# A change to a kernel

A Trainium2 kernel in Tile. Each change is traced through the code before it is run; then its result is given, and at the end why.

## The inputs

From the reference program:

~~~python
D_MODEL = 2048
BATCH = 1
SEQ = 256
DEPTH = 1
ATTN_WIDTH = D_MODEL // 2
RWKV_WIDTH = D_MODEL - ATTN_WIDTH
ATTN_HEAD_DIM = 64
ATTN_HEADS = ATTN_WIDTH // (2 * ATTN_HEAD_DIM)
RWKV_HEAD_SIZE = 64
RWKV_HEADS = RWKV_WIDTH // RWKV_HEAD_SIZE
DECAY_LORA = 64
ICLR_LORA = 64
GATE_LORA = 160
D_FF = 5632
Q_BLOCK = 128
LN_EPS = 1e-5
ATTN_NORM_EPS = 1e-5
GN_EPS = 64e-5
ATTN_COLS = 3 * ATTN_WIDTH
RWKV_COLS = 3 * RWKV_WIDTH + DECAY_LORA + ICLR_LORA + GATE_LORA
IN_COLS = ATTN_COLS + RWKV_COLS
kernel_name = "hymba_diffattn_rwkv7_macaron_deepnorm"
~~~

The reference program's inputs, by name, type and shape:

~~~text
x: float32 [1, 256, 2048]
ffn1_w_gate: float32 [1, 2048, 5632]
ffn1_w_up: float32 [1, 2048, 5632]
ffn1_w_down: float32 [1, 5632, 2048]
ln1_g: float32 [1, 2048]
ln1_b: float32 [1, 2048]
w_in: float32 [1, 2048, 6432]
lambda_q1: float32 [1, 64]
lambda_k1: float32 [1, 64]
lambda_q2: float32 [1, 64]
lambda_k2: float32 [1, 64]
attn_norm_g: float32 [1, 128]
rwkv_mu: float32 [1, 3360]
rwkv_w0: float32 [1, 1024]
rwkv_w2: float32 [1, 64, 1024]
rwkv_a0: float32 [1, 1024]
rwkv_a2: float32 [1, 64, 1024]
rwkv_g2: float32 [1, 160, 1024]
rwkv_k_k: float32 [1, 1024]
rwkv_k_a: float32 [1, 1024]
rwkv_r_k: float32 [1, 16, 64]
rwkv_gn_g: float32 [1, 1024]
rwkv_gn_b: float32 [1, 1024]
w_out: float32 [1, 2048, 2048]
ln2_g: float32 [1, 2048]
ln2_b: float32 [1, 2048]
ffn2_w_gate: float32 [1, 2048, 5632]
ffn2_w_up: float32 [1, 2048, 5632]
ffn2_w_down: float32 [1, 5632, 2048]
ln3_g: float32 [1, 2048]
ln3_b: float32 [1, 2048]
~~~

## The kernel

This version passes the check below. Parts that the changes do not touch are left out, as marked.

~~~python
import math
from contextlib import ExitStack
import numpy as np
import concourse.bass as bass
import concourse.tile as tile
from concourse import mybir
from concourse.masks import make_identity
F32 = mybir.dt.float32
F32R = mybir.dt.float32r
AF = mybir.ActivationFunctionType
ALU = mybir.AluOpType
AX = mybir.AxisListType
P = 128
D = 2048
S = 256
DFF = 5632
NB = 512
AW = 1024
NH = 8
ALPHA = 2.0 ** 0.25
LN_EPS = 1e-5
ATTN_EPS = 1e-5
GN_EPS = 64e-5
LAMBDA_INIT = 0.8 - 0.6 * math.exp(-0.3 * 0)
LDEC = math.exp(-0.5)
SCALE = 64 ** -0.5
LAG = {"ffn": 4, "mix": 2}
NW = {"ffn": 7, "mix": 5}
NRAW = 3
BANKS = {"tr": ("at", 2), "sm": ("sm", 2), "pr": ("pr", 1), "at": ("at", 2)}
BG = 1.6
AT = 0.5
def build(tc, A, out):
    nc = tc.nc
    ctx = ExitStack()
    cp = ctx.enter_context(tc.tile_pool(name="cp", bufs=1))
    sp = ctx.enter_context(tc.tile_pool(name="sp", bufs=2))
    hp = ctx.enter_context(tc.tile_pool(name="hp", bufs=1))
    xp = ctx.enter_context(tc.tile_pool(name="xp", bufs=1))
    wp = ctx.enter_context(tc.tile_pool(name="wp", bufs=1))
    dp = ctx.enter_context(tc.tile_pool(name="dp", bufs=1, space=bass.MemoryType.DRAM))
    pa = ctx.enter_context(tc.tile_pool(name="pa", bufs=3, space=bass.MemoryType.PSUM))
    hp.tile([P, 4 * (S + 2)], F32, tag="H3", name="h3")
    HT = {"lw": "H0", "T1": "H1", "T2": "H2", "k": "H4"}
    uid = [0]
    def nm(s):
        uid[0] += 1
        return f"{s}_{uid[0]}"
    V, SC, G, T = nc.vector, nc.scalar, nc.gpsimd, nc.tensor
    ident = cp.tile([P, P], F32, tag="ident", name="ident")
    make_identity(nc, ident)
    neghalf = cp.tile([P, 1], F32, tag="neghalf", name="neghalf")
    V.memset(neghalf, -0.5)
    xs = [dp.tile([P, D], F32, tag=f"xs{t}", name=f"xs{t}") for t in range(2)]
    xT = {}
    tr_bank = []
    def transpose_split(src, tt, q, store, on_dve=False):
        tr = tr_bank[-1]()
        for j in range(4):
            T.transpose(tr[:, j, :], src[:, j * P:(j + 1) * P], ident)
        split(tr, store, tt, q, on_dve)
    def split(src, store, tt, q, on_dve=False):
        hi = xp.tile([P, 4, P], F32R, tag=f"xh{tt}{q}", name=nm("xh"))
        lo = xp.tile([P, 4, P], F32R, tag=f"xl{tt}{q}", name=nm("xl"))
        (V.tensor_copy if on_dve else SC.copy)(out=hi, in_=src)
        V.tensor_tensor(out=lo, in0=src, in1=hi.bitcast(F32), op=ALU.subtract)
        store[(tt, q)] = (hi, lo)
    def x_lhs(tt, k):
        hi, lo = xT[(tt, k // 4)]
        return hi[:, k % 4, :], lo[:, k % 4, :]
    class Stream:
        def __init__(self):
            self.pend = []
            self.acc = {}
            self.bg = []
            self.credit = {}
            self.hooks = {}
            self.step = 0
            self.slot = 0
        def phase(self, name, pool):
            assert not self.pend
            self.name, self.pool, self.slot = name, pool, 0
        def mm(self, st, tt):
            blk, ki, n, wh, wl = st
            if ki == 0:
                self.acc[tt] = pa.tile([P, NB], F32, tag="acc", name=nm("acc"))
            acc = self.acc[tt]
            ks, w = blk["ks"], blk["w"]
            last = len(ks) - 1
            for j in range(n):
                hi, lo = blk["lhs"](tt, ks[ki + j][1])
                a = acc[:, :w]
                T.matmul(a, hi, wh[:, j, :w], start=(ki + j == 0), stop=False)
                T.matmul(a, hi, wl[:, j, :w], start=False, stop=False)
                T.matmul(a, lo, wh[:, j, :w], start=False, stop=(ki + j == last))
            if ki + n > last:
                blk["done"](tt, acc)
        def block(self, src, c0, w, ks, lhs, done):
            blk = dict(ks=ks, w=w, lhs=lhs, done=done)
            for ki in range(0, len(ks), 2):
                for f in self.hooks.get(self.step, ()):
                    f()
                self.step += 1
                n = 2
                r0 = ks[ki][0]
                raw = wp.tile([P, n, NB], F32, tag="raw", name=nm("raw"), bufs=NRAW)
                pool = wp if self.slot < NW["mix"] else self.pool
                wh, wl = (pool.tile([P, n, NB], F32R, tag=f"{t}{self.slot}", name=nm(t)) for t in ("wh", "wl"))
                self.slot = (self.slot + 1) % NW[self.name]
                g = 1 if self.step == 1 else n
                for k in range(0, n, g):
                    c = slice(k, k + g)
                    nc.sync.dma_start(out=raw[:, c, :w], in_=src[(r0 + k) * P:(r0 + k + g) * P, c0:c0 + w].rearrange("(k p) n -> p k n", p=P))
                for k in range(0, n, g):
                    c = slice(k, k + g)
                    SC.copy(out=wh[:, c, :w], in_=raw[:, c, :w])
                    V.tensor_tensor(out=wl[:, c, :w], in0=raw[:, c, :w], in1=wh[:, c, :w].bitcast(F32), op=ALU.subtract)
                st = (blk, ki, n, wh, wl)
                self.mm(st, 0)
                self.pend.append(st)
                if len(self.pend) > max(0, min(LAG[self.name], self.step // 4 - 1)):
                    self.mm(self.pend.pop(0), 1)
                self.run_bg()
        def flush(self):
            while self.pend:
                self.mm(self.pend.pop(0), 1)
        def spawn(self, gen, rate):
            self.bg.append(gen)
            self.credit[gen] = [0.0, rate]
        def run_bg(self):
            for g in list(self.bg):
                c = self.credit[g]
                c[0] = min(c[0], 0.0) + c[1]
                while c[0] > 0 and g in self.bg:
                    try:
                        cost = next(g)
                    except StopIteration:
                        self.bg.remove(g)
                        break
                    if cost is None:
                        break
                    c[0] -= cost
        def advance(self, g):
            try:
                return next(g) is not None
            except StopIteration:
                self.bg.remove(g)
                return True
        def drain(self, gens):
            while any(g in self.bg for g in gens):
                if not any([self.advance(g) for g in gens if g in self.bg]):
                    assert any([self.advance(g) for g in self.bg if g not in gens])
    stream = Stream()
    KX = [(k, k) for k in range(16)]
    def ln_tail(tt, y, st, gt, bt, last):
        mv = sp.tile([P, 2], F32, tag="mv", name=nm("mv"))
        V.bn_aggr(out=mv, in_=st)
        ve = sp.tile([P, 1], F32, tag="ve", name=nm("ve"))
        V.tensor_scalar(out=ve, in0=mv[:, 1:2], scalar1=LN_EPS, scalar2=None, op0=ALU.add)
        rs = sp.tile([P, 1], F32, tag="rs", name=nm("rs"))
        G.tensor_tensor(out=rs, in0=ve, in1=neghalf, op=ALU.pow)
        for q in range(4):
            c = slice(q * NB, (q + 1) * NB)
            yq = y[q]
            V.scalar_tensor_tensor(out=yq, in0=yq, scalar=mv[:, 0:1], in1=gt[:, c], op0=ALU.subtract, op1=ALU.mult)
            V.scalar_tensor_tensor(out=yq, in0=yq, scalar=rs, in1=bt[:, c], op0=ALU.mult, op1=ALU.add)
            if last:
                nc.sync.dma_start(out=out[tt * P:(tt + 1) * P, c], in_=yq)
            else:
                transpose_split(yq, tt, q, xT)
                nc.scalar.dma_start(out=xs[tt][:, c], in_=yq)
    def load_gb(pool, g, b, tg, tb, after=None):
        gt = (hp if tg == "J1" else pool).tile([P, D], F32, tag=tg, name=nm("lng"))
        bt = pool.tile([P, D], F32, tag=tb, name=nm("lnb"))
        if after is not None:
            G.tensor_copy(out=gt[:, 0:1], in_=after)
            G.tensor_copy(out=bt[:, 0:1], in_=after)
        nc.gpsimd.dma_start(out=gt, in_=g.to_broadcast([P, D]))
        nc.gpsimd.dma_start(out=bt, in_=b.to_broadcast([P, D]))
        return gt, bt
    def ffn(fp, wg, wu, wd, lg, lb, res, last, extra=None):
        y = [fp.tile([P, D], F32, tag=f"y{t}", name=nm("y")) for t in range(2)]
        st = [sp.tile([P, 4, 6], F32, tag=f"st{t}", name=nm("st"), bufs=1) for t in range(2)]
        gb = []
        j0 = 0
        for half, nj in enumerate((6, 5)):
            hT = {}
            sg = {}
            def gate_done(tt, acc):
                s = fp.tile([P, NB], F32, tag="sg", name=nm("sg"), bufs=2)
                SC.activation(out=s, in_=acc, func=AF.Silu)
                sg[tt] = s
            def up_done(tt, acc, j):
                h = fp.tile([P, NB], F32, tag="h", name=nm("h"), bufs=2)
                V.scalar_tensor_tensor(out=h, in0=sg[tt], scalar=0.5, in1=acc, op0=ALU.mult, op1=ALU.mult)
                tr = tr_bank[-1]()
                for i in range(4):
                    T.transpose(tr[:, i, :], h[:, i * P:(i + 1) * P], ident)
                if j < 3:
                    if tt == 0:
                        hT[j] = hp.tile([P, 4, 4, P], F32R, tag=f"J{j}", name=nm("hh"))
                    hi, lo = hT[j][:, 2 * tt], hT[j][:, 2 * tt + 1]
                else:
                    n = 3 * tt + j - 3
                    o = 8 if n == 3 else 0
                    hl = hp.tile([P, o + 8 * P], F32R, tag=f"H{n}", name=nm("hh"))
                    hi, lo = [hl[:, o + c:o + c + NB].rearrange("p (a b) -> p a b", a=4) for c in (0, NB)]
                SC.copy(out=hi, in_=tr)
                V.tensor_tensor(out=lo, in0=tr, in1=hi.bitcast(F32), op=ALU.subtract)
                hT[(tt, j)] = (hi, lo)
            for j in range(nj):
                c0 = (j0 + j) * NB
                stream.block(wg, c0, NB, KX, x_lhs, gate_done)
                stream.block(wu, c0, NB, KX, x_lhs, lambda tt, acc, j=j: up_done(tt, acc, j))
            def h_lhs(tt, k, hT=hT):
                hi, lo = hT[(tt, k // 4)]
                return hi[:, k % 4, :], lo[:, k % 4, :]
            if half == 0 and extra is not None:
                extra(hT[(0, 0)][0][:, 0, 0:1].bitcast(F32))
            if half == 1:
                gb = load_gb(fp, lg, lb, "lng", "lnb", hT[(0, 0)][0][:, 0, 0:1].bitcast(F32))
            def down_done(tt, acc, n, half=half, hT=hT):
                c = slice(n * NB, (n + 1) * NB)
                if half == 0:
                    rc = fp.tile([P, NB], F32, tag="rc", name=nm("rc"), bufs=2)
                    G.tensor_copy(out=rc[:, 0:1], in_=hT[(0, 0)][0][:, 0, 0:1].bitcast(F32))
                    nc.scalar.dma_start(out=rc, in_=res[tt][:, c])
                    V.scalar_tensor_tensor(out=y[tt][:, c], in0=rc, scalar=ALPHA, in1=acc, op0=ALU.mult, op1=ALU.add)
                else:
                    V.tensor_tensor(out=y[tt][:, c], in0=y[tt][:, c], in1=acc, op=ALU.add)
                    V.bn_stats(out=st[tt][:, n, :], in_=y[tt][:, c])
                    if n == 3:
                        ln_tail(tt, [y[tt][:, i * NB:(i + 1) * NB] for i in range(4)], st[tt], gb[0], gb[1], last)
            for n in range(4):
                ks = [(j0 * 4 + k, k) for k in range(nj * 4)]
                stream.block(wd, n * NB, NB, ks, h_lhs, lambda tt, acc, n=n, f=down_done: f(tt, acc, n))
            j0 += nj
    def mixer_consts(fp, after):
        sc = sp.tile([P, 1], F32, tag="sc", name="sc", bufs=1)
        with tc.issue_after(G.tensor_copy(out=sc, in_=after).ins):
            return mixer_tables(fp)
    def mixer_tables(fp):
        c = {}
        vr = fp.tile([96, P], F32, tag="vr", name="vr")
        V.memset(vr, 0.0)
        def rows(r, ap):
            n = ap.shape[-1] // P
            nc.gpsimd.dma_start(out=vr[r:r + n, :], in_=ap.rearrange("(r c) -> r c", c=P))
        mu = A["rwkv_mu"][0]
        rows(0, mu[0:3072])
        for i, k in enumerate(("rwkv_w0", "rwkv_a0", "rwkv_k_k", "rwkv_k_a")):
            rows(24 + 8 * i, A[k][0])
        nc.gpsimd.dma_start(out=vr[56:64, :], in_=A["rwkv_r_k"][0].rearrange("(r e) n -> r (e n)", e=2))
        rows(64, A["rwkv_gn_g"][0])
        rows(72, A["rwkv_gn_b"][0])
        rows(80, mu[3072:3328])
        nc.gpsimd.dma_start(out=vr[82:83, 0:32], in_=mu[3328:3360].rearrange("(r c) -> r c", r=1))
        rows(83, A["attn_norm_g"][0])
        vt = tr_bank[-1]()
        T.transpose(vt[:, 0, :96], vr, ident[:96, :96])
        vB = cp.tile([P, 96], F32, tag="vB", name="vB")
        V.tensor_copy(out=vB, in_=vt[:, 0, :96])
        om = cp.tile([P, 83], F32, tag="om", name="om")
        V.tensor_scalar(out=om, in0=vB[:, 0:83], scalar1=-1.0, scalar2=1.0, op0=ALU.mult, op1=ALU.add)
        c["om"] = om
        ge = cp.tile([P, 1], F32, tag="ge", name="ge")
        V.memset(ge, GN_EPS)
        c["ge"] = ge
        ng = cp.tile([P, 1], F32, tag="ng", name="ng")
        V.tensor_scalar(out=ng, in0=vB[:, 83:84], scalar1=1.0 - LAMBDA_INIT, scalar2=None, op0=ALU.mult)
        for k in ("maskq", "bones", "dist", "smask"):
            a = A[k]
            c[k] = cp.tile(list(a.shape), F32, tag=k, name=k)
            nc.gpsimd.dma_start(out=c[k], in_=a)
        lq = fp.tile([P, 4, 64], F32, tag="lq", name="lq")
        for i, k in enumerate(("lambda_q1", "lambda_k1", "lambda_q2", "lambda_k2")):
            nc.gpsimd.dma_start(out=lq[:, i, :], in_=A[k].to_broadcast([P, 64]))
        lp = fp.tile([P, 2, 64], F32, tag="lp", name="lp")
        V.tensor_tensor(out=lp, in0=lq[:, 0:4:2, :], in1=lq[:, 1:4:2, :], op=ALU.mult)
        ls = cp.tile([P, 2], F32, tag="ls", name="ls")
        V.tensor_reduce(out=ls, in_=lp, axis=AX.X, op=ALU.add)
        c["ls"] = ls
        c["vB"], c["ng"] = vB, ng
        return c
    def mix(mp, pq, C):
        vB, om = C["vB"], C["om"]
        def bank(tag, shape=(P, NB)):
            return pq.tile(list(shape), F32, tag=BANKS[tag][0], name=nm(tag), bufs=BANKS[tag][1])
# ... lines 289 to 292 left out
        neglam = cp.tile([P, 1], F32, tag="neglam", name="neglam")
        le = cp.tile([P, 2], F32, tag="le", name="le")
        SC.activation(out=le, in_=C["ls"], func=AF.Exp)
        V.tensor_tensor(out=neglam, in0=le[:, 1:2], in1=le[:, 0:1], op=ALU.subtract)
        V.tensor_scalar(out=neglam, in0=neglam, scalar1=-LAMBDA_INIT, scalar2=None, op0=ALU.add)
        def chan_major(acc, tt, widths, dst):
            tot = sum(widths)
            tm = mp.tile([P, NB], F32, tag="tm", name=nm("tm"), bufs=2)
            SC.copy(out=tm[:, :tot], in_=acc[:, :tot])
            tr = bank("tr", (P, 4, P))
            o = 0
            for i, w in enumerate(widths):
                T.transpose(tr[:w, i, :], tm[:, o:o + w], ident)
                o += w
            dst(tr)
        def shift(praw, i, mi, dst, n=P):
            df = mp.tile([P, S], F32, tag="itmp", name=nm("df"))
            SC.activation(out=df[:n], in_=praw[:n, i, 0:S], func=AF.Copy, scale=vB[:n, mi:mi + 1])
            x1 = praw[:n, i, 1:S + 1]
            d = df[:n]
            if len(dst.shape) == 3:
                x1 = x1.rearrange("p (c t) -> p c t", c=4)
                d = d.rearrange("p (c t) -> p c t", c=4)
            V.scalar_tensor_tensor(out=dst, in0=x1, scalar=om[:n, mi:mi + 1], in1=d, op0=ALU.mult, op1=ALU.add)
        def lora_done(tt, acc):
            if tt == 0:
                pr = hp.tile([P, 4, S + 1], F32, tag="J1", name=nm("praw"))
                V.memset(pr[:, :, 0:1], 0.0)
                lora["raw"] = pr
            pr = lora["raw"]
            def dst(tr):
                c = slice(1 + tt * P, 1 + (tt + 1) * P)
                V.tensor_copy(out=pr[:, 0:2, c], in_=tr[:, 0:2, :])
                V.tensor_copy(out=pr[0:32, 2, c], in_=tr[0:32, 2, :])
            chan_major(acc, tt, [P, P, 32], dst)
            if tt == 1:
                tw = mp.tile([P, S], F32, tag="tw", name="tw")
                g1 = mp.tile([P, S], F32, tag="gs1", name="gs1")
                g2 = mp.tile([32, S], F32, tag="gs2", name="gs2")
# ... lines 332 to 340 left out
        qq = hp.tile([P, 2, 4, S], F32, tag="J2", name="qq")
        Qt = mp.tile([P, 16 * S], F32, tag="Q", name="Q")
        Q = Qt.rearrange("p (a c e t) -> p a c e t", a=4, c=4, e=2)
        class Group:
            def __init__(self, g):
                self.AR = (hp, mp)[g].tile([P, 4, 4, 2, 64], F32, tag=("J0", "ARd")[g], name=nm("AR"))
                self.BK = mp.tile([P, 4, 4, 3, 64], F32, tag=("BKc", "BKd")[g], name=nm("BK"))
                self.vp = mp.tile([P, 4, 64 + S], F32, tag=("vv", "vvd")[g], name=nm("vv"))
                self.vv = self.vp[:, :, 64:]
                V.memset(self.vp[:, :, 0:64], 0.0)
                self.al, self.rh = self.AR[:, :, :, 0, :], self.AR[:, :, :, 1, :]
                self.be, self.ka, self.av = (self.BK[:, :, :, i, :] for i in range(3))
                self.tl = hp.tile([P, 4, S], F32, tag=HT["T2"], name=nm("tl")) if g == 0 else mp.tile([P, 4, S], F32, tag="tl", name=nm("tl"))
                self.cum = hp.tile([P, 4, S], F32, tag=HT["T1"], name=nm("cum")) if g == 0 else qq[:, 1]
        def rwkv_start(g, prev=None):
            gr = Group(g)
            st = {"prev": prev, "group": gr}
            if prev is not None:
                prev["next"] = st
            st["gen"] = rwkv_group(g, st)
            stream.spawn(st["gen"], BG)
            return st
        def rwkv_cols(g, st):
            gr = st["group"]
            def done(tt, acc, i):
                if tt == 0:
                    pr = hp.tile([P, 4, S + 1], F32, tag="J1" if g == 0 and i == 2 else "H3", name=nm("praw"))
                    V.memset(pr[:, :, 0:1], 0.0)
                    st["raw"] = pr
                pr = st["raw"]
                chan_major(acc, tt, [P] * 4, lambda tr: SC.copy(out=pr[:, :, 1 + tt * P:1 + (tt + 1) * P], in_=tr))
                if tt == 1:
                    for p in range(4):
                        d = (gr.rh[:, p], gr.ka[:, p], gr.vv[:, p, :])[i]
                        shift(pr, p, 8 * i + 4 * g + p, d)
                    st["rkv"[i]] = True
                    if i == 2:
                        st["gen2"] = rwkv_values(g, st)
                        stream.spawn(st["gen2"], BG)
            for i in (1, 0, 2):
                stream.block(w_in, R0 + i * AW + g * NB, NB, KX, x_lhs, lambda tt, acc, i=i: done(tt, acc, i))
        def col(i, g, p):
            k = 24 + 8 * i + 4 * g + p
            return vB[:, k:k + 1]
        def v4(t):
            return t.rearrange("p a (c t) -> p a c t", c=4)
        def t4(tag):
            return hp.tile([P, 4, S], F32, tag=HT[tag], name=nm(tag))
        def merge(x):
            return x.rearrange("p a c t -> p (a c) t")
        def rwkv_values(g, st):
# ... lines 392 to 395 left out
            SV = hp.tile([P, 4, 4, 2, 64], F32, tag="J1", name=nm("SV"))
# ... lines 397 to 416 left out
        def rwkv_group(g, st):
# ... lines 418 to 468 left out
            PC = mp.tile([P, 4, 4], F32, tag="PC", name=nm("PC"), bufs=2)
# ... lines 470 to 493 left out
            dU = dp.tile([64, 32, 32], F32, tag="dU", name=nm("dU"))
            dY = dp.tile([64, 32, 32], F32, tag="dY", name=nm("dY"))
            dYT = dp.tile([32, 32, 32], F32, tag="dYT", name=nm("dYT"))
# ... lines 497 to 501 left out
            U = hp.tile([64, 32, 32], F32, tag=HT["T1"], name=nm("U"))
            nc.scalar.dma_start(out=U, in_=dU)
            Y = hp.tile([64, 32, 32], F32, tag=HT["T2"], name=nm("Y"))
# ... lines 505 to 507 left out
            for j in range(31, 0, -1):
                tmp = mp.tile([64, 256], F32, tag="Rs", name=nm("itmp"))
# ... lines 510 to 520 left out
            SV = st["SV"]
            TT = hp.tile([P, 16, 64], F32, tag=HT["lw"], name=nm("TT"))
# ... lines 523 to 525 left out
            YT = hp.tile([P, 16, 32], F32, tag=HT["T1"], name=nm("YT"))
            PT = hp.tile([P, 16, 32], F32, tag=HT["T2"], name=nm("PT"))
# ... lines 528 to 550 left out
            BT = [hp.tile([P, 8, 2, 64], F32, tag=HT[f"T{i + 1}"], name=nm("BT")) for i in range(2)]
# ... lines 552 to 563 left out
            for c in range(4):
# ... lines 565 to 569 left out
                Rs = mp.tile([P, 4, 64], F32, tag="Rs", name=nm("Rs"))
# ... lines 571 to 580 left out
                if c < 3:
# ... lines 582 to 585 left out
                    Sn = mp.tile([P, 4, 64], F32, tag="St", name=nm("St"), bufs=2)
# ... lines 587 to 613 left out
            gt = (hp, mp)[g].tile([P, 2, NB], F32, tag=("J0", "ARd")[g], name=nm("g2"))
# ... lines 615 to 646 left out
            o = (hp, mp)[g].tile([P, 4, S], F32, tag=("H3", "vvd")[g], name=nm("og"))
# ... lines 648 to 660 left out
        def attn_cols(g):
            st = {"q": qq[:, g],
                  "k": hp.tile([P, 4, S], F32, tag=HT["k"], name=nm("k"))}
            vj = hp.tile([P, 2, NB], F32, tag="H5", name=nm("v"))
            vt = [vj[:, t] for t in range(2)]
            st["v"] = vt
            def vdone(tt, acc):
                SC.copy(out=vt[tt], in_=acc)
            def qkdone(tt, acc, n):
                chan_major(acc, tt, [P] * 4, lambda tr: SC.copy(out=st[n][:, :, tt * P:(tt + 1) * P], in_=tr))
                if n == "q" and tt == 1:
                    st["left"] = 2
                    st["gens"] = [attn_heads(g, st, (i, i + 2)) for i in range(2)]
                    for x in st["gens"]:
                        stream.spawn(x, AT)
# ... lines 676 to 679 left out
        def attn_heads(g, st, heads):
            q, k, vt = st["q"], st["k"], st["v"]
            W = 3 * P
            spans = [slice(0, P), slice(P, W)]
            for h in heads:
                slope = 2.0 ** (-8.0 * (4 * g + h + 1) / NH)
                s = mp.tile([P, 2, W], F32, tag="s", name=nm("s"), bufs=2)
                mx = mp.tile([P, 2, 2], F32, tag="mx", name=nm("mx"), bufs=2)
                sm = mp.tile([P, 2, 2], F32, tag="ssum", name=nm("ssum"), bufs=2)
                rr = mp.tile([P, 2, 2], F32, tag="rr", name=nm("rr"), bufs=2)
# ... lines 690 to 707 left out
                for qb in range(2):
                    V.tensor_scalar(out=s[:, 0, spans[qb]], in0=s[:, 0, spans[qb]], scalar1=rr[:, qb, 0:1], scalar2=None, op0=ALU.mult)
                    V.scalar_tensor_tensor(out=s[:, 0, spans[qb]], in0=s[:, 1, spans[qb]], scalar=rr[:, qb, 1:2],
                                           in1=s[:, 0, spans[qb]], op0=ALU.mult, op1=ALU.add)
                yield 0.6
                tr = bank("at", (P, 4, P))
                for b in range(3):
                    T.transpose(tr[:, b, :], s[:, 0, b * P:(b + 1) * P], ident)
                pT = mp.tile([P, 3, P], F32, tag="pT", name=nm("pT"))
                SC.copy(out=pT, in_=tr[:, 0:3, :])
                yield 0.6
                po = bank("at", (P, 2, P))
                hc = slice(h * P, (h + 1) * P)
                T.matmul(po[:, 0, :], pT[:, 0, :], vt[0][:, hc], start=True, stop=True)
                T.matmul(po[:, 1, :], pT[:, 1, :], vt[0][:, hc], start=True, stop=False)
                T.matmul(po[:, 1, :], pT[:, 2, :], vt[1][:, hc], start=False, stop=True)
                ot = mp.tile([P, 2, P], F32, tag="ot", name=nm("ot"), bufs=2)
                ss = mp.tile([P, 2, 2], F32, tag="ss", name=nm("ss"), bufs=2)
                vr = mp.tile([P, 2, 2], F32, tag="vr", name=nm("vr"), bufs=2)
                fl = mp.tile([P, 2, 2], F32, tag="fl", name=nm("fl"), bufs=2)
                rs = mp.tile([P, 2, 2], F32, tag="ars", name=nm("ars"), bufs=2)
                for qb in range(2):
                    SC.activation(out=ot[:, qb, :], in_=po[:, qb, :], func=AF.Square, scale=2.0 ** -70, accum_out=ss[:, 1, qb:qb + 1])
                V.tensor_scalar(out=ot, in0=po, scalar1=1e18, scalar2=-1e18, op0=ALU.min, op1=ALU.max)
                for qb in range(2):
                    SC.activation(out=ot[:, qb, :], in_=ot[:, qb, :], func=AF.Square, accum_out=ss[:, 0, qb:qb + 1])
                yield 0.6
                V.tensor_scalar(out=vr[:, 0], in0=ss[:, 0], scalar1=1.0 / P, scalar2=ATTN_EPS, op0=ALU.mult, op1=ALU.add)
                V.tensor_scalar(out=vr[:, 1], in0=ss[:, 1], scalar1=1.0 / P, scalar2=1e-30, op0=ALU.mult, op1=ALU.max)
                G.tensor_tensor(out=rs, in0=vr, in1=neghalf[:, :, None].to_broadcast([P, 2, 2]), op=ALU.pow)
                V.tensor_scalar(out=fl[:, 0], in0=vr[:, 0], scalar1=1e30, scalar2=None, op0=ALU.is_le)
                V.tensor_scalar(out=fl[:, 1], in0=ss[:, 1], scalar1=2.0 ** -12, scalar2=2.0 ** -70, op0=ALU.is_lt, op1=ALU.mult)
                V.scalar_tensor_tensor(out=fl[:, 1], in0=vr[:, 0], scalar=1e30, in1=fl[:, 1], op0=ALU.is_gt, op1=ALU.mult)
                V.tensor_tensor(out=rs, in0=rs, in1=fl, op=ALU.mult)
                V.tensor_tensor(out=rs[:, 0], in0=rs[:, 0], in1=rs[:, 1], op=ALU.add)
                for qb in range(2):
                    V.tensor_scalar(out=ot[:, qb, :], in0=po[:, qb, :], scalar1=rs[:, 0, qb:qb + 1], scalar2=None, op0=ALU.mult)
                yield 0.6
                tr = bank("at", (P, 4, P))
                for qb in range(2):
                    T.transpose(tr[:, qb, :], ot[:, qb, :], ident)
                V.tensor_scalar(out=q[:, h, :], in0=tr[:, 0:2, :].rearrange("p a b -> p (a b)"), scalar1=C["ng"], scalar2=None, op0=ALU.mult)
                yield 0.6
            st["left"] -= 1
            if st["left"] == 0:
                res[g] = q
        def gens(*sts):
            return [g for st in sts for g in [st.get("gen"), st.get("gen2")] + st.get("gens", []) if g is not None]
        r1 = rwkv_start(0)
        rwkv_cols(0, r1)
        r2 = rwkv_start(1, r1)
        a1 = attn_cols(0)
        rwkv_cols(1, r2)
        stream.drain(gens(a1))
        a2 = attn_cols(1)
        stream.flush()
        oT = {}
        def ready(q):
            stream.drain(gens((a1, a2, r1, r2)[q]))
            for tt in range(2):
                split(res[q][:, :, tt * P:(tt + 1) * P], oT, tt, q)
        def o_lhs(tt, k):
            hi, lo = oT[(tt, k // 4)]
            return hi[:, k % 4, :], lo[:, k % 4, :]
        st = [sp.tile([P, 4, 6], F32, tag=f"st{t}", name=nm("st"), bufs=1) for t in range(2)]
        gb = []
        parts = [(0, 2), (1,), (3,)]
        rot = [0]
        def mix_bank():
            rot[0] += 1
            return bank(("sm", "at")[rot[0] % 2], (P, 4, P))
        tr_bank.append(mix_bank)
        def o_done(tt, acc, n, i):
            c = slice(n * NB, (n + 1) * NB)
            if i == 0:
                rc = mp.tile([P, NB], F32, tag="tm", name=nm("rc"), bufs=2)
                nc.scalar.dma_start(out=rc, in_=xs[tt][:, c])
                V.scalar_tensor_tensor(out=y[tt][n], in0=rc, scalar=ALPHA, in1=acc, op0=ALU.mult, op1=ALU.add)
            else:
                V.tensor_tensor(out=y[tt][n], in0=y[tt][n], in1=acc, op=ALU.add)
            if i == len(parts) - 1:
                V.bn_stats(out=st[tt][:, n, :], in_=y[tt][n])
                if n == 3:
                    ln_tail(tt, y[tt], st[tt], gb[0], gb[1], False)
        for i, qs in enumerate(parts):
            for q in qs:
                ready(q)
            if i == 0:
                yt = [hp.tile([P, 4, NB], F32, tag="J0", name=nm("y")), mp.tile([P, 4, NB], F32, tag="BKc", name=nm("y"))]
                y = [[yt[n // 2][:, 2 * (n % 2) + t, :] for n in range(4)] for t in range(2)]
            if 3 in qs:
                gb.extend(load_gb(mp, A["ln2_g"], A["ln2_b"], "J1", "Q"))
            ks = [(4 * q + j, 4 * q + j) for q in qs for j in range(4)]
            for n in range(4):
                stream.block(A["w_out"][0], n * NB, NB, ks, o_lhs, lambda tt, acc, n=n, i=i: o_done(tt, acc, n, i))
    def ffn_bank(pool):
        return lambda: pool.tile([P, 4, P], F32, tag="tr", name=nm("tr"))
    with tc.tile_pool(name="fp1", bufs=1) as fp, tc.tile_pool(name="pt1", bufs=4, space=bass.MemoryType.PSUM) as pt:
        tr_bank.append(ffn_bank(pt))
        stream.phase("ffn", fp)
        xc = [fp.tile([P, D], F32, tag=f"y{tt}", name=nm("xc")) for tt in range(2)]
        def load_x(tt, q):
            c = slice(q * NB, (q + 1) * NB)
            nc.sync.dma_start(out=xc[tt][:, c], in_=A["x"][0, tt * P:(tt + 1) * P, c])
            transpose_split(xc[tt][:, c], tt, q, xT, tt == 0 and q < 2)
        for q in range(4):
            stream.hooks[2 * q] = [lambda q=q, t=t: load_x(t, q) for t in range(2)]
        xr = [A["x"][0, t * P:(t + 1) * P, :] for t in range(2)]
        C = {}
        ffn(fp, A["ffn1_w_gate"][0], A["ffn1_w_up"][0], A["ffn1_w_down"][0], A["ln1_g"], A["ln1_b"], xr, False,
            lambda after: C.update(mixer_consts(fp, after)))
        stream.flush()
    with tc.tile_pool(name="mp", bufs=1) as mp, tc.tile_pool(name="pq", bufs=1, space=bass.MemoryType.PSUM) as pq:
        stream.phase("mix", mp)
        mix(mp, pq, C)
        stream.flush()
    with tc.tile_pool(name="fp2", bufs=1) as fp, tc.tile_pool(name="pt2", bufs=4, space=bass.MemoryType.PSUM) as pt:
        tr_bank.append(ffn_bank(pt))
        stream.phase("ffn", fp)
        ffn(fp, A["ffn2_w_gate"][0], A["ffn2_w_up"][0], A["ffn2_w_down"][0], A["ln3_g"], A["ln3_b"], xs, True)
        stream.flush()
    ctx.close()
_INS = ["x", "ffn1_w_gate", "ffn1_w_up", "ffn1_w_down", "ln1_g", "ln1_b", "w_in", "lambda_q1", "lambda_k1",
        "lambda_q2", "lambda_k2", "attn_norm_g", "rwkv_mu", "rwkv_w0", "rwkv_w2", "rwkv_a0", "rwkv_a2", "rwkv_g2",
        "rwkv_k_k", "rwkv_k_a", "rwkv_r_k", "rwkv_gn_g", "rwkv_gn_b", "w_out", "ln2_g", "ln2_b",
        "ffn2_w_gate", "ffn2_w_up", "ffn2_w_down", "ln3_g", "ln3_b"]
def constants():
    i = np.arange(P)
    s, t = i[:, None] % 64, i[None, :] % 64
    maskq = np.where(i[None, :] < 64, s < t, s <= t).astype(np.float32)
    bones = (i[:, None] // 64 == i[None, :] // 64).astype(np.float32)
    m = np.concatenate([np.arange(P), np.arange(S) - P])
    dist = (i[:, None] - m[None, :]).astype(np.float32)
    dist = np.where(dist >= 0, dist, np.float32(1e36)).astype(np.float32)
    smask = np.broadcast_to((np.arange(S) % 64 != 0).astype(np.float32), (P, S))
    return {"maskq": maskq, "bones": bones, "dist": dist, "smask": np.ascontiguousarray(smask)}
def kernel(**inputs):
    import concourse.bacc as bacc
    from concourse.bass_utils import run_bass_kernel_spmd
    nc = bacc.Bacc("TRN2", target_bir_lowering=False, num_devices=1, dynamic_dma_scratch_size=2048)
    arrays, args = {}, {}
    data = {n: inputs[n] for n in _INS}
    data.update(constants())
    for n, a in data.items():
        a = np.ascontiguousarray(a)
        arrays[f"in_{n}_dram"] = a
        args[n] = nc.dram_tensor(f"in_{n}_dram", a.shape, mybir.dt.from_np(a.dtype), kind="ExternalInput").ap()
    out = nc.dram_tensor("out_0_dram", (1, S, D), F32, kind="ExternalOutput").ap()
    with tile.TileContext(nc, schedule_with_timeline_sim=True) as tc:
        build(tc, args, out[0])
    r = run_bass_kernel_spmd(nc, [arrays], core_ids=[0])
    return r.results[0]["out_0_dram"]
~~~

## The check

Each version is built for the chip and then run in the instruction-level simulator with its race detector on. The run must end, and the outputs must be finite and agree with the reference within bounds. A version can fail by a data race, a semaphore race, a deadlock, NaN or inf, wrong values, a read of memory that it has not written, or a refusal by the build. The simulator fills memory that was never written with NaN and refuses most reads of bytes that still belong to an earlier tile. Tile gives a tile its slot at its first write; tiles of one tag take their slots in the order in which the code first writes them, while other ready work may be reordered; a deadlock over slots is found when the kernel is built.

## Change 1, to the kernel above

~~~diff
--- before.py
+++ after.py
@@ -24,9 +24,11 @@
 LAMBDA_INIT = 0.8 - 0.6 * math.exp(-0.3 * 0)
 LDEC = math.exp(-0.5)
 SCALE = 64 ** -0.5
-LAG = {"ffn": 4, "mix": 2}
-NW = {"ffn": 7, "mix": 5}
-NRAW = 3
+LAG = {"ffn": 1, "mix": 2}
+NW = {"ffn": 4, "mix": 5}
+NRAW = {"ffn": 8, "mix": 3}
+WIDE = {"ffn": 3, "mix": 2}
+NACC = {"ffn": 6, "mix": 3}
 BANKS = {"tr": ("at", 2), "sm": ("sm", 2), "pr": ("pr", 1), "at": ("at", 2)}
 BG = 1.6
 AT = 0.5
@@ -37,9 +39,8 @@
     sp = ctx.enter_context(tc.tile_pool(name="sp", bufs=2))
     hp = ctx.enter_context(tc.tile_pool(name="hp", bufs=1))
     xp = ctx.enter_context(tc.tile_pool(name="xp", bufs=1))
-    wp = ctx.enter_context(tc.tile_pool(name="wp", bufs=1))
     dp = ctx.enter_context(tc.tile_pool(name="dp", bufs=1, space=bass.MemoryType.DRAM))
-    pa = ctx.enter_context(tc.tile_pool(name="pa", bufs=3, space=bass.MemoryType.PSUM))
+    pa = ctx.enter_context(tc.tile_pool(name="pa", bufs=1, space=bass.MemoryType.PSUM))
     hp.tile([P, 4 * (S + 2)], F32, tag="H3", name="h3")
     HT = {"lw": "H0", "T1": "H1", "T2": "H2", "k": "H4"}
     uid = [0]
@@ -77,50 +78,98 @@
             self.hooks = {}
             self.step = 0
             self.slot = 0
-        def phase(self, name, pool):
+        def phase(self, name, pool, banks=None):
             assert not self.pend
-            self.name, self.pool, self.slot = name, pool, 0
+            self.name, self.pool, self.banks, self.slot, self.rot = name, pool, banks, 0, 0
+            self.wide = WIDE[name]
+        def bank(self):
+            i = self.rot
+            self.rot = (self.rot + 1) % NACC[self.name]
+            return (pa if i < 3 else self.banks).tile([P, NB], F32, tag=f"acc{i}", name=nm("acc"))
+        def load(self, src, r0, n, c0, w=NB, g=None):
+            raw = self.pool.tile([P, self.wide, NB], F32, tag="raw", name=nm("raw"), bufs=NRAW[self.name])
+            for k in range(0, n, g or n):
+                m = g or n
+                nc.sync.dma_start(out=raw[:, k:k + m, :w], in_=src[(r0 + k) * P:(r0 + k + m) * P, c0:c0 + w].rearrange("(k p) n -> p k n", p=P))
+            return raw
+        def halves(self, raw, n, w=NB, g=None):
+            wh, wl = (self.pool.tile([P, self.wide, NB], F32R, tag=f"{t}{self.slot}", name=nm(t)) for t in ("wh", "wl"))
+            self.slot = (self.slot + 1) % NW[self.name]
+            for k in range(0, n, g or n):
+                c = slice(k, k + (g or n))
+                SC.copy(out=wh[:, c, :w], in_=raw[:, c, :w])
+                V.tensor_tensor(out=wl[:, c, :w], in0=raw[:, c, :w], in1=wh[:, c, :w].bitcast(F32), op=ALU.subtract)
+            return wh, wl
+        def product(self, acc, lhs, n, wh, wl, first, last, w=NB):
+            a = acc[:, :w]
+            for j in range(n):
+                hi, lo = lhs(j)
+                T.matmul(a, hi, wh[:, j, :w], start=first and j == 0, stop=False, skip_group_check=True)
+                T.matmul(a, hi, wl[:, j, :w], start=False, stop=False, skip_group_check=True)
+                T.matmul(a, lo, wh[:, j, :w], start=False, stop=last and j == n - 1, skip_group_check=True)
         def mm(self, st, tt):
             blk, ki, n, wh, wl = st
+            ks = blk["ks"]
             if ki == 0:
-                self.acc[tt] = pa.tile([P, NB], F32, tag="acc", name=nm("acc"))
-            acc = self.acc[tt]
-            ks, w = blk["ks"], blk["w"]
-            last = len(ks) - 1
-            for j in range(n):
-                hi, lo = blk["lhs"](tt, ks[ki + j][1])
-                a = acc[:, :w]
-                T.matmul(a, hi, wh[:, j, :w], start=(ki + j == 0), stop=False)
-                T.matmul(a, hi, wl[:, j, :w], start=False, stop=False)
-                T.matmul(a, lo, wh[:, j, :w], start=False, stop=(ki + j == last))
-            if ki + n > last:
-                blk["done"](tt, acc)
-        def block(self, src, c0, w, ks, lhs, done):
+                self.acc[tt] = self.bank()
+            last = ki + n == len(ks)
+            self.product(self.acc[tt], lambda j: blk["lhs"](tt, ks[ki + j][1]), n, wh, wl, ki == 0, last, blk["w"])
+            if last:
+                blk["done"](tt, self.acc[tt])
+        def block(self, src, c0, w, ks, lhs, done, wide=None):
             blk = dict(ks=ks, w=w, lhs=lhs, done=done)
-            for ki in range(0, len(ks), 2):
+            wide = wide or self.wide
+            ki = 0
+            while ki < len(ks):
+                left = len(ks) - ki
+                n = wide if left % wide == 0 or left > 2 * wide else min(2, left)
                 for f in self.hooks.get(self.step, ()):
                     f()
                 self.step += 1
-                n = 2
-                r0 = ks[ki][0]
-                raw = wp.tile([P, n, NB], F32, tag="raw", name=nm("raw"), bufs=NRAW)
-                pool = wp if self.slot < NW["mix"] else self.pool
-                wh, wl = (pool.tile([P, n, NB], F32R, tag=f"{t}{self.slot}", name=nm(t)) for t in ("wh", "wl"))
-                self.slot = (self.slot + 1) % NW[self.name]
-                g = 1 if self.step == 1 else n
-                for k in range(0, n, g):
-                    c = slice(k, k + g)
-                    nc.sync.dma_start(out=raw[:, c, :w], in_=src[(r0 + k) * P:(r0 + k + g) * P, c0:c0 + w].rearrange("(k p) n -> p k n", p=P))
-                for k in range(0, n, g):
-                    c = slice(k, k + g)
-                    SC.copy(out=wh[:, c, :w], in_=raw[:, c, :w])
-                    V.tensor_tensor(out=wl[:, c, :w], in0=raw[:, c, :w], in1=wh[:, c, :w].bitcast(F32), op=ALU.subtract)
-                st = (blk, ki, n, wh, wl)
+                g = 1 if self.step == 1 else None
+                raw = self.load(src, ks[ki][0], n, c0, w, g)
+                st = (blk, ki, n) + self.halves(raw, n, w, g)
                 self.mm(st, 0)
                 self.pend.append(st)
                 if len(self.pend) > max(0, min(LAG[self.name], self.step // 4 - 1)):
                     self.mm(self.pend.pop(0), 1)
                 self.run_bg()
+                ki += n
+        def two_blocks(self, srcs, c0, x, comb, done):
+            s0, s1 = srcs
+            a, z, u, w, v = (self.bank() for i in range(5))
+            A11, A12, A21, A22 = ((lambda j, t=t, k=k: x(t, k + j)) for t in range(2) for k in (0, 3))
+            r11 = self.load(s0, 0, 3, c0)
+            self.product(a, A11, 3, *self.halves(r11, 3), True, False)
+            r12 = self.load(s1, 0, 3, c0)
+            V.tensor_tensor(out=r11, in0=r12, in1=r11, op=ALU.subtract)
+            self.product(z, comb(0), 3, *self.halves(r11, 3), True, True)
+            SC.copy(out=u, in_=a)
+            r22 = self.load(s1, 3, 3, c0)
+            V.tensor_tensor(out=r12, in0=r22, in1=r12, op=ALU.subtract)
+            V.tensor_tensor(out=r11, in0=r22, in1=r11, op=ALU.subtract)
+            self.product(u, comb(1), 3, *self.halves(r11, 3), False, False)
+            s5 = self.pool.tile([P, NB], F32, tag="s5", name=nm("s5"))
+            SC.copy(out=s5, in_=z)
+            SC.copy(out=w, in_=u)
+            r21 = self.load(s0, 3, 3, c0)
+            self.product(a, A12, 3, *self.halves(r21, 3), False, False)
+            V.tensor_tensor(out=u, in0=u, in1=s5, op=ALU.add)
+            self.product(w, comb(2), 3, *self.halves(r12, 3), False, False)
+            V.tensor_tensor(out=v, in0=w, in1=s5, op=ALU.add)
+            self.product(u, comb(3), 3, *self.halves(r22, 3), False, False)
+            V.tensor_tensor(out=r11, in0=r21, in1=r11, op=ALU.subtract)
+            rest = [(6, 3), (9, 3), (12, 2), (14, 2)]
+            for i, (src, banks) in enumerate(((s0, (a, w)), (s1, (u, v)))):
+                for k, n in rest:
+                    raw = self.load(src, k, n, c0)
+                    h = self.halves(raw, n)
+                    for t in range(2):
+                        if i == 0 and k == 6 and t == 1:
+                            self.product(w, A22, 3, *self.halves(r11, 3), False, False)
+                        self.product(banks[t], lambda j: x(t, k + j), n, *h, False, k == 14)
+                        if k == 14:
+                            done(i, t, banks[t])
         def flush(self):
             while self.pend:
                 self.mm(self.pend.pop(0), 1)
@@ -162,27 +211,48 @@
         for q in range(4):
             c = slice(q * NB, (q + 1) * NB)
             yq = y[q]
-            V.scalar_tensor_tensor(out=yq, in0=yq, scalar=mv[:, 0:1], in1=gt[:, c], op0=ALU.subtract, op1=ALU.mult)
-            V.scalar_tensor_tensor(out=yq, in0=yq, scalar=rs, in1=bt[:, c], op0=ALU.mult, op1=ALU.add)
+            V.scalar_tensor_tensor(out=yq, in0=yq, scalar=mv[:, 0:1], in1=gt[q], op0=ALU.subtract, op1=ALU.mult)
+            V.scalar_tensor_tensor(out=yq, in0=yq, scalar=rs, in1=bt[q], op0=ALU.mult, op1=ALU.add)
             if last:
                 nc.sync.dma_start(out=out[tt * P:(tt + 1) * P, c], in_=yq)
             else:
                 transpose_split(yq, tt, q, xT)
                 nc.scalar.dma_start(out=xs[tt][:, c], in_=yq)
-    def load_gb(pool, g, b, tg, tb, after=None):
-        gt = (hp if tg == "J1" else pool).tile([P, D], F32, tag=tg, name=nm("lng"))
+    def load_gb(pool, g, b, tg, tb):
+        gt = hp.tile([P, D], F32, tag=tg, name=nm("lng"))
         bt = pool.tile([P, D], F32, tag=tb, name=nm("lnb"))
-        if after is not None:
-            G.tensor_copy(out=gt[:, 0:1], in_=after)
-            G.tensor_copy(out=bt[:, 0:1], in_=after)
         nc.gpsimd.dma_start(out=gt, in_=g.to_broadcast([P, D]))
         nc.gpsimd.dma_start(out=bt, in_=b.to_broadcast([P, D]))
-        return gt, bt
+        return [[t[:, q * NB:(q + 1) * NB] for q in range(4)] for t in (gt, bt)]
+    def load_gb_over_x(g, b):
+        gb = [[], []]
+        for q in range(4):
+            for i, (t, a) in enumerate((("xh", g), ("xl", b))):
+                o = xp.tile([P, NB], F32, tag=f"{t}1{q}", name=nm("lngb"))
+                nc.gpsimd.dma_start(out=o, in_=a[:, q * NB:(q + 1) * NB].to_broadcast([P, NB]))
+                gb[i].append(o)
+        return gb
     def ffn(fp, wg, wu, wd, lg, lb, res, last, extra=None):
         y = [fp.tile([P, D], F32, tag=f"y{t}", name=nm("y")) for t in range(2)]
         st = [sp.tile([P, 4, 6], F32, tag=f"st{t}", name=nm("st"), bufs=1) for t in range(2)]
         gb = []
         j0 = 0
+        def combinations():
+            raws = [fp.tile([P, 2, 6, P], F32, tag="raw", name=nm("xs"), bufs=NRAW["ffn"]) for i in range(2)]
+            xr, sr = raws[0], raws[1].rearrange("p a b c -> p (a b) c").rearrange("p (s k) c -> p s k c", s=4)
+            for t in range(2):
+                for q, n in ((0, 4), (1, 2)):
+                    hi, lo = xT[(t, q)]
+                    V.tensor_tensor(out=xr[:, t, 4 * q:4 * q + n], in0=hi[:, :n].bitcast(F32), in1=lo[:, :n].bitcast(F32), op=ALU.add)
+            x11, x12, x21, x22 = (xr[:, t, 3 * i:3 * i + 3] for t in range(2) for i in range(2))
+            V.tensor_tensor(out=sr[:, 0], in0=x21, in1=x22, op=ALU.add)
+            V.tensor_tensor(out=sr[:, 1], in0=sr[:, 0], in1=x11, op=ALU.subtract)
+            V.tensor_tensor(out=sr[:, 2], in0=x11, in1=x21, op=ALU.subtract)
+            V.tensor_tensor(out=sr[:, 3], in0=x12, in1=sr[:, 1], op=ALU.subtract)
+            sh, sl = (fp.tile([P, 4, 3, P], F32R, tag=t, name=nm(t)) for t in ("xsh", "xsl"))
+            SC.copy(out=sh, in_=sr)
+            V.tensor_tensor(out=sl, in0=sr, in1=sh.bitcast(F32), op=ALU.subtract)
+            return lambda i: lambda j: (sh[:, i, j, :], sl[:, i, j, :])
         for half, nj in enumerate((6, 5)):
             hT = {}
             sg = {}
@@ -210,19 +280,24 @@
                 hT[(tt, j)] = (hi, lo)
             for j in range(nj):
                 c0 = (j0 + j) * NB
-                stream.block(wg, c0, NB, KX, x_lhs, gate_done)
-                stream.block(wu, c0, NB, KX, x_lhs, lambda tt, acc, j=j: up_done(tt, acc, j))
+                if j0 + j == 0:
+                    stream.block(wg, c0, NB, KX, x_lhs, gate_done, 2)
+                    comb = combinations()
+                    stream.block(wu, c0, NB, KX, x_lhs, lambda tt, acc, j=j: up_done(tt, acc, j))
+                    stream.flush()
+                else:
+                    stream.two_blocks((wg, wu), c0, x_lhs, comb, lambda i, tt, acc, j=j: up_done(tt, acc, j) if i else gate_done(tt, acc))
             def h_lhs(tt, k, hT=hT):
                 hi, lo = hT[(tt, k // 4)]
                 return hi[:, k % 4, :], lo[:, k % 4, :]
             if half == 0 and extra is not None:
                 extra(hT[(0, 0)][0][:, 0, 0:1].bitcast(F32))
             if half == 1:
-                gb = load_gb(fp, lg, lb, "lng", "lnb", hT[(0, 0)][0][:, 0, 0:1].bitcast(F32))
+                gb = load_gb_over_x(lg, lb)
             def down_done(tt, acc, n, half=half, hT=hT):
                 c = slice(n * NB, (n + 1) * NB)
                 if half == 0:
-                    rc = fp.tile([P, NB], F32, tag="rc", name=nm("rc"), bufs=2)
+                    rc = fp.tile([P, NB], F32, tag="sg", name=nm("rc"), bufs=2)
                     G.tensor_copy(out=rc[:, 0:1], in_=hT[(0, 0)][0][:, 0, 0:1].bitcast(F32))
                     nc.scalar.dma_start(out=rc, in_=res[tt][:, c])
                     V.scalar_tensor_tensor(out=y[tt][:, c], in0=rc, scalar=ALPHA, in1=acc, op0=ALU.mult, op1=ALU.add)
@@ -801,10 +876,10 @@
             for n in range(4):
                 stream.block(A["w_out"][0], n * NB, NB, ks, o_lhs, lambda tt, acc, n=n, i=i: o_done(tt, acc, n, i))
     def ffn_bank(pool):
-        return lambda: pool.tile([P, 4, P], F32, tag="tr", name=nm("tr"))
-    with tc.tile_pool(name="fp1", bufs=1) as fp, tc.tile_pool(name="pt1", bufs=4, space=bass.MemoryType.PSUM) as pt:
+        return lambda: pool.tile([P, 4, P], F32, tag="tr", name=nm("tr"), bufs=2)
+    with tc.tile_pool(name="fp1", bufs=1, reuse_waits="tile") as fp, tc.tile_pool(name="pt1", bufs=1, space=bass.MemoryType.PSUM, reuse_waits="tile") as pt:
         tr_bank.append(ffn_bank(pt))
-        stream.phase("ffn", fp)
+        stream.phase("ffn", fp, pt)
         xc = [fp.tile([P, D], F32, tag=f"y{tt}", name=nm("xc")) for tt in range(2)]
         def load_x(tt, q):
             c = slice(q * NB, (q + 1) * NB)
@@ -817,13 +892,13 @@
         ffn(fp, A["ffn1_w_gate"][0], A["ffn1_w_up"][0], A["ffn1_w_down"][0], A["ln1_g"], A["ln1_b"], xr, False,
             lambda after: C.update(mixer_consts(fp, after)))
         stream.flush()
-    with tc.tile_pool(name="mp", bufs=1) as mp, tc.tile_pool(name="pq", bufs=1, space=bass.MemoryType.PSUM) as pq:
+    with tc.tile_pool(name="mp", bufs=1, reuse_waits="tile") as mp, tc.tile_pool(name="pq", bufs=1, space=bass.MemoryType.PSUM, reuse_waits="tile") as pq:
         stream.phase("mix", mp)
         mix(mp, pq, C)
         stream.flush()
-    with tc.tile_pool(name="fp2", bufs=1) as fp, tc.tile_pool(name="pt2", bufs=4, space=bass.MemoryType.PSUM) as pt:
+    with tc.tile_pool(name="fp2", bufs=1, reuse_waits="tile") as fp, tc.tile_pool(name="pt2", bufs=1, space=bass.MemoryType.PSUM, reuse_waits="tile") as pt:
         tr_bank.append(ffn_bank(pt))
-        stream.phase("ffn", fp)
+        stream.phase("ffn", fp, pt)
         ffn(fp, A["ffn2_w_gate"][0], A["ffn2_w_up"][0], A["ffn2_w_down"][0], A["ln3_g"], A["ln3_b"], xs, True)
         stream.flush()
     ctx.close()
~~~

### Trace

1. The diff, in order.
 - Constants: `LAG["ffn"]` 4→1, `NW["ffn"]` 7→4. `NRAW` becomes per phase (8/3). `WIDE` and `NACC` are new.
 - Pool `wp` goes, so raw/wh/wl move to the phase pool. `pa` gets tags acc0..acc2, one buffer each.
 - `Stream`: `bank()` rotates acc0..acc5. `load`, `halves`, `product` and a variable-width `block` are added.
 - `two_blocks`: a seven-product scheme on five banks, tag `s5`, raw tiles rewritten in place.
 - `ln_tail` takes g/b as lists. `load_gb_over_x` writes xp tags `xh1q`/`xl1q`.
 - `ffn`: `combinations` (two raw tiles, `xsh`, `xsl`). Gate/up goes through `two_blocks` except at j0+j==0. `rc` moves to tag `sg`.
 - Phase pools get `reuse_waits="tile"`, and the PSUM tag `tr` gets 2 buffers.

2. Is the algebra right? P1 = A11·B11 goes to `a`. r11 becomes T1 = B12−B11 and z = S1·T1 = P5. Then r12 becomes T3 = B22−B12, and r11 becomes T2 = B22−T1. u = P1+P6; w copies u before s5 is added, then gains P7. v = w+P5. u = P1+P6+P5+P3. r11 = B21−T2 = −T4, so w gains −P4. `sr` holds S1, S2 = S1−A11, S3 = A11−A21, S4 = A12−S2, in the order that comb(0..3) uses. Both column blocks of both row tiles come out right over k 0..5, and `rest` adds 6..15.

3. Do matmuls with `start=False` add onto u, w and v, which ScalarE or VectorE has seeded? The Trainium skill's PSUM page says such writes leave the written-bits alone, so the bits must already be set. First use in ffn1: the wg block took banks 0 and 1, wu took 2 and 3, so rot=4. Hence a=4, z=5, u=0, w=1, v=2. Banks 0, 1, 2 were written over all 512 columns by matmuls in those blocks. Next call: a=3, z=4, u=5, w=0, v=1, and bank 5 was written as z. In ffn2, rot restarts at 0 and the same opening blocks write 0..3. The seeds are therefore added to.

4. Operand rules: `V.tensor_tensor(out=v, in0=w, in1=s5...)` has one PSUM input, and s5 is in SBUF. `SC.copy(out=u, in_=a)` stays fp32. PSUM banks in ffn: 3 (pa) + 3 + 2 = 8; mix: 3 + at 2 + sm 2 + pr 1 = 8. Legal.

5. Space in ffn1, bytes per partition. fp: raw 8×6144=49152, wh/wl 8×6144=49152, xsh+xsl 12288, s5 2048, y 16384, sg 4096, h 4096, vr 512, lq 1024, lp 512 = 139264. hp: 3×8192 + 5×4096 + 4128 = 49184. xp: 16×2048 = 32768. cp's printed tags come to about 5024 with 32-byte padding, and sp to 416. The sum is 226656. Against 229376 less the kernel's 2048 scratch, of which about 227,200 can be used, about 500 remain. Left-out lines could add a small tile, so the printed lines show a fit and no more.

6. Width loop: 16 gives 3,3,3,3,2,2; 24 gives eight 3s; 20 gives 3,3,3,3,3,2,3. `wide=2` on the first block gives eight steps, so the hooks at 0, 2, 4, 6 load each x quarter before k=4q. `combinations` reads quarters 0 and 1 after that block. Each read has its writer.

7. Which pending work crosses into `two_blocks`? `block` pops only on `if len(self.pend) > max(0, min(LAG...))`, which is 1 here, so one entry always remains at the end of a block. For j0+j==0 the code calls `stream.flush()` before any `two_blocks`. After half 0's four down blocks nothing flushes: `j0 += nj` follows, and half 1 begins with j0+j=6, so it goes straight to `two_blocks`, which never touches `pend`. The last step of down n=3 for tt=1 is left over. Its matmuls and `down_done(1, acc, 3)` are emitted only at the second step of half 1's first down block: the first step appends and then pops it. Correction: that pop is already in the first step, since the length becomes 2 there. Either way it comes after all five of half 1's `two_blocks` calls.

8. Which bank does it hold? Entering half 0's down blocks, rot = (4+25)%6 = 5. The tiles are n0: 5,0; n1: 1,2; n2: 3,4; n3: 5,0. So tt=1 of n=3 holds bank 0, and rot=1. Half 1, first call: a=1, z=2, u=3, w=4, v=5. Second call: a=0. Its first matmul needs acc0, one buffer, still owned by the pending accumulator until `down_done` reads it.

9. Can the scheduler run that later-emitted work early? The leftover matmuls depend only on half 0's hT, wh and wl, so they could be reordered forward. The reader of the accumulator is `V.scalar_tensor_tensor(out=y[tt][:, c], in0=rc, ..., in1=acc...)`, and rc is now `tag="sg"` with 2 buffers. Its first write, `G.tensor_copy(out=rc[:, 0:1]...)`, comes in code order after half 1's ten sg tiles from `gate_done`. Tiles of one tag are first written in code order, so rc waits for the sg tiles of the second call. Those are Silu of that call's bank `a`, which is bank 0. Bank 0 waits for the reader, the reader waits for rc, rc waits for sg, sg waits for bank 0. The cycle closes.

10. A second cycle crosses the same rc: its `G.tensor_copy` reads half 0's hT[(0,0)] in tag J0, so J0 is not released until rc is written. Half 1's `up_done` at j=0 must write J0 first; it too is stuck.

11. Remaining places. `load_gb_over_x` takes `xh1q`/`xl1q` after half 1's gate/up products have read them, and none later reads x; closed. In mix, width 2 with 3 raw and 5 slots keeps the old pattern, and `block` pops there.

12. Weighing: arithmetic, written-bits and operands hold, and space is tight yet fits on the printed lines. The cycle in step 9 does not depend on timing, because code order within tag `sg` and the single buffer of acc0 fix it. The forecast is a deadlock over slots, found while the kernel is being built in ffn1's second half.

Verdict before the run: it deadlocks (chance of passing: 4 in 100).

### Result

The version deadlocked.

~~~text
DeadlockException: Deadlock detected!
Tile lngb_755_4386 (needed by I-4387, InstDMACopy from kernel.py::232) is waiting for a slot of tag 'xh10' of pool 'xp' (bufs=1); all of that tag's slots are held by xh_11_110.
Tile lngb_756_4388 (needed by I-4389, InstDMACopy from kernel.py::232) is waiting for a slot of tag 'xl10' of pool 'xp' (bufs=1); all of that tag's slots are held by xl_12_111.
Tile lngb_757_4390 (needed by I-4391, InstDMACopy from kernel.py::232) is waiting for a slot of tag 'xh11' of pool 'xp' (bufs=1); all of that tag's slots are held by xh_25_171.
Tile lngb_758_4392 (needed by I-4393, InstDMACopy from kernel.py::232) is waiting for a slot of tag 'xl11' of pool 'xp' (bufs=1); all of that tag's slots are held by xl_26_172.
Tile lngb_759_4394 (needed by I-4395, InstDMACopy from kernel.py::232) is waiting for a slot of tag 'xh12' of pool 'xp' (bufs=1); all of that tag's slots are held by xh_37_227.
Tile lngb_760_4396 (needed by I-4397, InstDMACopy from kernel.py::232) is waiting for a slot of tag 'xl12' of pool 'xp' (bufs=1); all of that tag's slots are held by xl_38_228.
Tile lngb_761_4398 (needed by I-4399, InstDMACopy from kernel.py::232) is waiting for a slot of tag 'xh13' of pool 'xp' (bufs=1); all of that tag's slots are held by xh_49_283.
Tile lngb_762_4400 (needed by I-4401, InstDMACopy from kernel.py::232) is waiting for a slot of tag 'xl13' of pool 'xp' (bufs=1); all of that tag's slots are held by xl_50_284.
Tile wh_551_3237 (needed by I-3239, InstTensorCopy from kernel.py::100) is waiting for a slot of tag 'wh0' of pool 'fp1' (bufs=1); all of that tag's slots are held by wh_539_3171.
Tile acc_533_3164 (needed by I-3175, InstMatmult from kernel.py::107) is waiting for a slot of tag 'acc0' of pool 'pa' (bufs=1); all of that tag's slots are held by acc_458_2701.
Tile hh_530_3146 (needed by I-3147, InstTensorCopy from kernel.py::278) is waiting for a slot of tag 'J0' of pool 'hp' (bufs=1); all of that tag's slots are held by hh_85_470.
[cut]
~~~

## Trying a fix

Step 9 found this cycle: acc_533 waits for acc0 behind the pending acc_458. Step 10 gives the other: hh_530 waits for J0 behind hh_85. Flushing at the head of two_blocks supplies the missing done callback before any new bank or sg tile, at every call.

~~~diff
--- before.py
+++ after.py
@@ -137,4 +137,5 @@
                 ki += n
         def two_blocks(self, srcs, c0, x, comb, done):
+            self.flush()
             s0, s1 = srcs
             a, z, u, w, v = (self.bank() for i in range(5))
~~~

Half 0's last accumulator and its rc now precede half 1's sg tiles, so acc0 and J0 are released by earlier code, and the lngb tiles follow. Bank rotation is unchanged, since flush completes an accumulator already allocated. No space is added. The remaining risks are the looser numerical path of the seven products, and the new pool waits, which the deadlock may have hidden. Chance of passing: 83 in 100.

The patched version passed the check.

The run confirms that emitting the tail before `two_blocks` ends the deadlock, and that space, values and pool waits pass as patched, though not on a chip. The patch cures the fault. It gives up only the lag of one tt=1 product group into half 1, once in each ffn call, and keeps the change otherwise. Every other call finds `pend` empty. A flush after half 0's down blocks would give the same order.

## Why change 1 failed

The deciding rule is stated with the check: tiles of one tag are first written in code order, and a deadlock over slots is found when the kernel is built. A tail emitted late therefore cannot take its `sg` slot ahead of gate tiles whose own products need the tail's bank. In the earlier passing kernel half 1 began with `stream.block`, which popped the lagged entries, and `rc` had a tag of its own.

On a chip. The build stops while the instructions are being ordered, so no program exists and nothing reaches a chip.

The trace in hindsight. Steps 7 to 9 decided it, and the bank 0 and J0 waits are among those printed; the `sg` link is not. Two slips. Step 7's "emitted only at the second step" is false, as the step itself then corrects: one entry plus one makes 2, above 1, so the first step pops it. Step 9's "Those are Silu of that call's bank `a`" holds only for tt=0; tt=1 reads `w`, bank 3 there, and the cycle stands on the tt=0 tile. Step 10's J0 wait went with the same patch, since the tail now precedes `two_blocks`. The patched version's pass agrees with the algebra and written-bits of steps 2 and 3, which the deadlocked build never got to run, and with the fit of step 5.

To carry over. When a new path bypasses the routine that drains a lagged work list, check which slots the leftover entry holds, and whether its own tiles share a tag whose earlier first writes need those slots.
